# Expert hidden-state transpose in the MoE loop moved from TensorE and ScalarE to 32×32 VectorE transposes

A Trainium2 kernel in raw Bass, reviewed for correctness before it was run.

## The reference

~~~python
import jax, jax.numpy as jnp
from jax import lax
import numpy as np
D_MODEL = 1024
BATCH = 1
SEQ = 256
DEPTH = 2
CHUNK = 64
PLE_DIM = 256
EPS = 1e-6
N_EVEN = (DEPTH + 1) // 2
N_ODD = DEPTH // 2
MIX_WIDTH = D_MODEL
A_HEADS = 8
A_HEAD_DIM = MIX_WIDTH // 2 // A_HEADS
A_WIDTH = A_HEADS * A_HEAD_DIM
GMLP_BLOCK = 128
B_WIDTH = MIX_WIDTH - A_WIDTH
CONV_W = 3
AB_IN = 2 * A_WIDTH + 3 * B_WIDTH
C_HEAD_DIM = 128
C_HEADS = D_MODEL // C_HEAD_DIM
C_WIDTH = C_HEADS * C_HEAD_DIM
D_FF = ((8 * D_MODEL // 3 + 127) // 128) * 128
N_EXPERTS = 8
TOP_K = 2
E_FF = 7 * D_MODEL // 2
kernel_name = "hybrid_gmlp_shortconv_hgrn2_moe_trunk"
def rms_norm(x, g):
    xf = x.astype(jnp.float32)
    y = xf * lax.rsqrt(jnp.mean(xf * xf, axis=-1, keepdims=True) + EPS)
    return (y * g.astype(jnp.float32)).astype(x.dtype)
def layer_norm(x, g, b):
    xf = x.astype(jnp.float32)
    mu = jnp.mean(xf, axis=-1, keepdims=True)
    xc = xf - mu
    y = xc * lax.rsqrt(jnp.mean(xc * xc, axis=-1, keepdims=True) + EPS)
    return (y * g.astype(jnp.float32) + b.astype(jnp.float32)).astype(x.dtype)
def swiglu(h, w_gu, w_down):
    gate, up = jnp.split(h @ w_gu, 2, axis=-1)
    return (jax.nn.silu(gate) * up) @ w_down
def gmlp_spatial_gate(u, v, ln_g, ln_b, w_s, b_s):
    bsz, s, _ = u.shape
    nb = s // GMLP_BLOCK
    v = v.reshape(bsz, s, A_HEADS, A_HEAD_DIM)
    v = layer_norm(v, ln_g.reshape(A_HEADS, A_HEAD_DIM), ln_b.reshape(A_HEADS, A_HEAD_DIM))
    v = v.reshape(bsz, nb, GMLP_BLOCK, A_HEADS, A_HEAD_DIM)
    chunk_id = jnp.arange(GMLP_BLOCK) // CHUNK
    mask = chunk_id[None, :] <= chunk_id[:, None]
    w = jnp.where(mask[None], w_s, 0)
    f = jnp.einsum('hij,bnjhd->bnihd', w, v) + b_s.T[:, :, None]
    return u * f.reshape(bsz, s, A_WIDTH)
def causal_depthwise_conv(x, w):
    return lax.conv_general_dilated(
        x, w[:, None, :], window_strides=(1,), padding=[(CONV_W - 1, 0)],
        dimension_numbers=('NWC', 'WIO', 'NWC'), feature_group_count=x.shape[-1])
def mixer_ab(h, w_in, a_ln_g, a_ln_b, a_ws, a_bs, b_conv, w_out):
    z = h @ w_in
    u, v, xb, cg, bg = jnp.split(
        z, [A_WIDTH, 2 * A_WIDTH, 2 * A_WIDTH + B_WIDTH, 2 * A_WIDTH + 2 * B_WIDTH], axis=-1)
    ya = gmlp_spatial_gate(jax.nn.gelu(u), jax.nn.gelu(v), a_ln_g, a_ln_b, a_ws, a_bs)
    yb = bg * causal_depthwise_conv(cg * xb, b_conv)
    return jnp.concatenate([ya, yb], axis=-1) @ w_out
def hgrn2(h, w_in, lb, o_norm_g, w_out):
    bsz, s, _ = h.shape
    n = s // CHUNK
    q, f, i, g = jnp.split(h @ w_in, 4, axis=-1)
    forget = lb + (1.0 - lb) * jax.nn.sigmoid(f.astype(jnp.float32))
    log_f = jnp.log(forget)
    k = 1.0 - forget
    q = jax.nn.silu(q.astype(jnp.float32))
    i = i.astype(jnp.float32)
    def to_chunks(t):
        return t.reshape(bsz, n, CHUNK, C_HEADS, C_HEAD_DIM).transpose(1, 0, 3, 2, 4)
    causal = jnp.tril(jnp.ones((CHUNK, CHUNK), dtype=bool))
    def step(state, inp):
        qc, kc, ic, lfc = inp
        b = jnp.cumsum(lfc, axis=2)
        o_inter = jnp.einsum('bhtk,bhkv->bhtv', qc * jnp.exp(b), state)
        diff = b[:, :, :, None, :] - b[:, :, None, :, :]
        decay = jnp.exp(jnp.where(causal[:, :, None], diff, -jnp.inf))
        attn = jnp.einsum('bhtk,bhsk,bhtsk->bhts', qc, kc, decay)
        o = o_inter + jnp.einsum('bhts,bhsv->bhtv', attn, ic)
        b_last = b[:, :, -1:, :]
        k_dec = kc * jnp.exp(b_last - b)
        new_state = jnp.exp(b_last[:, :, 0, :])[..., None] * state + \
            jnp.einsum('bhsk,bhsv->bhkv', k_dec, ic)
        return new_state, o
    state0 = jnp.zeros((bsz, C_HEADS, C_HEAD_DIM, C_HEAD_DIM), jnp.float32)
    _, o = lax.scan(step, state0, (to_chunks(q), to_chunks(k), to_chunks(i), to_chunks(log_f)))
    o = o.transpose(1, 0, 3, 2, 4).reshape(bsz, s, C_HEADS, C_HEAD_DIM).astype(h.dtype)
    o = rms_norm(o, o_norm_g.reshape(C_HEADS, C_HEAD_DIM)).reshape(bsz, s, C_WIDTH)
    return (o * jax.nn.silu(g)) @ w_out
def moe_swiglu(h, w_router, b_router, w_gu, w_down):
    logits = (h @ w_router).astype(jnp.float32) + b_router.astype(jnp.float32)
    top_logit, top_idx = lax.top_k(logits, TOP_K)
    top_w = jax.nn.softmax(top_logit, axis=-1)
    gates = jnp.sum(jax.nn.one_hot(top_idx, N_EXPERTS, dtype=jnp.float32) * top_w[..., None], axis=-2)
    gates = gates.astype(h.dtype)
    out = jnp.zeros_like(h)
    for e in range(N_EXPERTS):
        out = out + gates[..., e:e + 1] * swiglu(h, w_gu[e], w_down[e])
    return out
def setup_inputs(seed: int = 0) -> dict:
    key = jax.random.key(seed)
    ks = iter(jax.random.split(key, 32))
    f32 = jnp.float32
    def nrm(shape, scale):
        return jax.random.normal(next(ks), shape, f32) * scale
    return {
        "x": nrm((BATCH, SEQ, D_MODEL), 1.0),
        "p": nrm((DEPTH, BATCH, SEQ, PLE_DIM), 1.0),
        "norm_g": 1.0 + nrm((DEPTH, 4, D_MODEL), 0.1),
        "w_in_ab": nrm((N_EVEN, D_MODEL, AB_IN), D_MODEL ** -0.5),
        "a_ln_g": 1.0 + nrm((N_EVEN, A_WIDTH), 0.1),
        "a_ln_b": nrm((N_EVEN, A_WIDTH), 0.1),
        "a_ws": nrm((N_EVEN, A_HEADS, GMLP_BLOCK, GMLP_BLOCK), GMLP_BLOCK ** -0.5),
        "a_bs": 1.0 + nrm((N_EVEN, A_HEADS, GMLP_BLOCK), 0.1),
        "b_conv": nrm((N_EVEN, CONV_W, B_WIDTH), CONV_W ** -0.5),
        "w_out_ab": nrm((N_EVEN, MIX_WIDTH, D_MODEL), MIX_WIDTH ** -0.5),
        "ffn_w_gu": nrm((N_EVEN, D_MODEL, 2 * D_FF), D_MODEL ** -0.5),
        "ffn_w_down": nrm((N_EVEN, D_FF, D_MODEL), D_FF ** -0.5),
        "w_in_c": nrm((N_ODD, D_MODEL, 4 * C_WIDTH), D_MODEL ** -0.5),
        "lb_param": nrm((DEPTH, C_WIDTH), 0.5),
        "c_onorm_g": 1.0 + nrm((N_ODD, C_WIDTH), 0.1),
        "w_out_c": nrm((N_ODD, C_WIDTH, D_MODEL), C_WIDTH ** -0.5),
        "w_router": nrm((N_ODD, D_MODEL, N_EXPERTS), D_MODEL ** -0.5),
        "b_router": nrm((N_ODD, N_EXPERTS), 0.01),
        "e_w_gu": nrm((N_ODD, N_EXPERTS, D_MODEL, 2 * E_FF), D_MODEL ** -0.5),
        "e_w_down": nrm((N_ODD, N_EXPERTS, E_FF, D_MODEL), E_FF ** -0.5),
        "ple_w_proj": nrm((DEPTH, PLE_DIM, D_MODEL), PLE_DIM ** -0.5),
        "ple_w_gate": nrm((DEPTH, D_MODEL, D_MODEL), D_MODEL ** -0.5),
    }
def reference(x, p, norm_g, w_in_ab, a_ln_g, a_ln_b, a_ws, a_bs, b_conv, w_out_ab,
              ffn_w_gu, ffn_w_down, w_in_c, lb_param, c_onorm_g, w_out_c,
              w_router, b_router, e_w_gu, e_w_down, ple_w_proj, ple_w_gate):
    sm = jax.nn.softmax(lb_param.astype(jnp.float32), axis=0)
    lower_bounds = jnp.cumsum(sm, axis=0) - sm[0:1]
    for layer in range(DEPTH):
        j = layer // 2
        hn = rms_norm(x, norm_g[layer, 0])
        if layer % 2 == 0:
            mix = mixer_ab(hn, w_in_ab[j], a_ln_g[j], a_ln_b[j], a_ws[j], a_bs[j],
                           b_conv[j], w_out_ab[j])
        else:
            mix = hgrn2(hn, w_in_c[j], lower_bounds[layer], c_onorm_g[j], w_out_c[j])
        x = x + rms_norm(mix, norm_g[layer, 1])
        hn = rms_norm(x, norm_g[layer, 2])
        if layer % 2 == 0:
            ffn = swiglu(hn, ffn_w_gu[j], ffn_w_down[j])
        else:
            ffn = moe_swiglu(hn, w_router[j], b_router[j], e_w_gu[j], e_w_down[j])
        x = x + rms_norm(ffn, norm_g[layer, 3])
        gate = jax.nn.sigmoid(x @ ple_w_gate[layer])
        x = x + gate * (p[layer] @ ple_w_proj[layer])
    return x
_drawn_inputs = setup_inputs
def setup_inputs(seed=0):
    import zlib
    import numpy as np
    out = dict(_drawn_inputs(seed))
    spreads = {}
    factors = {}
    for name, (base, spread) in spreads.items():
        noise = np.random.default_rng([zlib.crc32(name.encode()), seed]).standard_normal(out[name].shape)
        drawn = base * np.exp(spread * noise) if base else spread * noise
        out[name] = __import__('jax').numpy.asarray(drawn.astype(out[name].dtype))
    for name, factor in factors.items():
        out[name] = (out[name] * factor).astype(out[name].dtype)
    return out
~~~

## The kernel before

This version passed the check below.

Parts that the change does not touch are left out, as marked.

~~~python
from contextlib import ExitStack
import concourse.bass as bass
from concourse import mybir
ALU = mybir.AluOpType
ACT = mybir.ActivationFunctionType
AXX = mybir.AxisListType.X
F32 = mybir.dt.float32
F32R = mybir.dt.float32r
BF16 = mybir.dt.bfloat16
I32 = mybir.dt.int32
U8 = mybir.dt.uint8
P = 128
RING = 6
RAW = 3
GW = 2048
HW = GW // 2
N = 512
EPS = 1e-6
V_N00, V_N02, V_N10, V_N12, V_LB0, V_LB1, V_ABS, V_CONV, V_ON, V_COLS = 0, 8, 16, 24, 32, 40, 48, 56, 68, 76
def trunk(nc, x_d, pT_d, columns_d, norm_g, w_in_ab, a_ln_g, a_ln_b, wsT_d, w_out_ab, ffn_w_gu,
          ffn_w_down, w_in_c, c_onorm_g, w_out_c, w_router, b_router, e_w_gu, e_w_down,
          ple_w_proj, ple_w_gate, out_d):
    _, SEQ, D = x_d.shape
    T = SEQ // P
    KT = D // P
    HK = KT // 2
    FF = ffn_w_down.shape[1]
    FB = FF // 256
    E = e_w_down.shape[1]
    EF = e_w_down.shape[2]
    EU = EF // N
    ITEM = 6 * EU
    CAP = 96
    MAIN = 4 * CAP
    XTRA = T * P * 2 // (CAP + 1)
    assert 3 * CAP >= T * P
    ITEMS = E + XTRA
    HEADS, HD = 8, 128
    AH, AD = wsT_d.shape[1], a_ln_g.shape[1] // wsT_d.shape[1]
    AW = AH * AD
    G_AB = 0
    G_OUT = G_AB + 2 * 5
    G_FFN = G_OUT + 4
    G_PLE0 = G_FFN + 3 * FB
    G_INC = G_PLE0 + 5
    G_OUTC = G_INC + 16
    G_MOE = G_OUTC + 4
    assert G_MOE % RING == 0 and ITEM % RING == 0 and G_MOE % RAW == 0
    with ExitStack() as ctx:
        def sb(name, shape, dt=F32):
            return ctx.enter_context(nc.sbuf_tensor(name, shape, dt))
        def sem(name):
            return ctx.enter_context(nc.semaphore(name))
# ... lines 54 to 64 left out
        SC = sb("SC", [P, 9 * 1024 + 8])
# ... lines 66 to 86 left out
        PS = ctx.enter_context(nc.psum_tensor("PS", [P, 8, N], F32))
# ... lines 88 to 103 left out
        PAIRS = (FB - 3) // 2 - 1
# ... lines 105 to 131 left out
        ROWS = 2 * SEQ
        ybuf = nc.dram_tensor("ybuf", [ROWS + P, D], F32).ap()
        xbuf = nc.dram_tensor("xbuf", [SEQ, D], F32).ap()
# ... lines 135 to 212 left out
        GATHERED = (6, 7, 2, 5)
        Y_OUT, Y_FFN, Y_PLE0, Y_OUTC, Y_MOE, Y_PLE1 = 0, 2, 5, 7, 9, 10
        ROOT = D ** -0.5
# ... lines 216 to 226 left out
        MEANS = [("x", 0, 0), ("x", 0, 1), ("y", 0, 0), ("y", 0, 1), ("x", 1, 0), ("x", 1, 1), ("y", 1, 0), ("y", 1, 1),
# ... lines 228 to 233 left out
        def _(sp):
            def load(g, src, turns=0, first=False):
                back = RAW if g < G_MOE or first else RING
                for s in range(2):
                    part = slice(s * HW, (s + 1) * HW)
                    if g >= RAW:
                        free = lo_done if g < G_MOE or first else used
                        sp.wait_ge(free, turns * 2 * RING + (2 * (g - back) + s + 1))
                    sp.dma_start(raw_part(g, s), src[:, part]).then_inc(raw_full[raw_slot(g)][s], 16)
            for h in range(2):
# ... lines 244 to 289 left out
            def unit_down(g, e, u, turns):
                for j in range(2):
                    for s in range(2):
                        src = dn[bass.ds(e, 1), bass.ds(u * (N * D) + (2 * j + s) * P * D, P * D)]
                        sp.wait_ge(used, turns * 2 * RING + (2 * (g + j - RING) + s + 1))
                        sp.dma_start(raw_part(g + j, s), src.rearrange("e (p m) -> p (e m)", p=P)).then_inc(
                            raw_full[raw_slot(g + j)][s], 16)
# ... lines 297 to 327 left out
        def _(pool):
# ... lines 329 to 407 left out
            write_rows(last_item)
            pool.wait_ge(rows_written, last_item * 16 + 16)
            pool.wait_ge(gat_done, last_item * 2 + 4)
            pool.sem_inc(y_seen, 1)
            pool.dma_start(acc, ybuf[0:SEQ, :].rearrange("(t p) n -> p t n", p=P)).then_inc(y_loaded, 16)
            pool.dma_start(xn[:, :, :], ybuf[SEQ:ROWS, :].rearrange("(t p) n -> p t n", p=P)).then_inc(y_loaded, 16)
            pool.wait_ge(used, last_item * (EU * 2 * RING) + (2 * (G_MOE + ITEM - 4)))
            pool.sem_inc(y_seen, 1)
            pool.dma_start(gain[:, :], gains[3].broadcast_to([P, D])).then_inc(gain_full, 16)
# ... lines 417 to 419 left out
        def _(pe):
# ... lines 421 to 425 left out
            OUT, OUT_FINAL = 4, 6
# ... lines 427 to 434 left out
            def half_granule(g, pair, h, first, last, turns=0):
                for s in range(2):
                    pe.wait_ge(lo_done, turns * 2 * RING + (2 * g + s + 1))
                    for t in range(T):
                        m = part(g, s, t, pair, h, first, last)
                    m.then_inc(used, 1)
            def seg(g, pair, h, t, first, last, ready=None, closing=False, turns=0):
                if ready is not None:
                    pe.wait_ge(xT_ready, 2 * (ready + t) + h + 1)
                for s in range(2):
                    if t == 0:
                        pe.wait_ge(lo_done, turns * 2 * RING + (2 * g + s + 1))
                    m = part(g, s, t, pair, h, first, last)
                    if t == T - 1:
                        m.then_inc(used, 1)
                if closing and t == 0:
                    m.then_inc(y_half, 1)
# ... lines 452 to 532 left out
            def ffn_turn(n, b):
                pe.wait_ge(h_ready, n)
                hv = hh.rearrange("p (t q r) -> p t r q", t=T, r=2)
                for r in range(2):
                    for t in range(T):
                        c = (r * T + t) * P
                        m = pe.transpose(PS[:, 2 * (b % 2), c:c + P], hv[:, t, r, :], ident[:, :])
                m.then_inc(hT_psum, 1)
            def down_part(g, r, c, t, start, stop, turned=hT_views):
                w = slice(r * D + c * N, r * D + (c + 1) * N)
                return split_matmul(PS[:, 4 + 2 * t + c, :], turned[0][:, r * T + t, :], turned[1][:, r * T + t, :],
                                    w_hi[:, g % RING, w], w_lo[:, g % RING, w], start, stop)
            def down_half(g, r, turns=0, first=False):
                pe.wait_ge(lo_done, turns * 2 * RING + (2 * g + r + 1))
                for c in range(2):
                    for t in range(T):
                        m = down_part(g, r, c, t, first and r == 0, False)
                m.then_inc(used, 1)
            def ffn_down(g, n, turns=0, first=False):
                pe.wait_ge(hT_ready, n)
                for r in range(2):
                    down_half(g, r, turns, first)
            def ffn_last(g, n):
                pe.wait_ge(hT_ready, n)
                pe.wait_ge(lo_done, 2 * g + 2)
                for t in range(T):
                    for c in range(2):
                        for r in range(2):
                            m = down_part(g, r, c, t, False, r == 1, hT_last)
                            if t == T - 1 and c == 1:
                                m.then_inc(used, 1)
                        if not (t == T - 1 and c == 1):
                            m.then_inc(y_half, 1)
# ... lines 566 to 590 left out
            ffn_gu(G_FFN + 11, 4, PAIRS)
            pe.wait_ge(hT_ready, FB - 1)
            down_half(G_FFN + 13, 0, PAIRS)
            ffn_turn(FB, 4)
            down_half(G_FFN + 13, 1, PAIRS)
            ffn_last(G_PLE0 - 1, FB)
            def proj_half(layer, g, kk, turns=0, counts=(1, 1)):
                pe.wait_ge(lo_done, turns * 2 * RING + (2 * g + kk + 1))
                for c in range(2):
                    for t in range(T):
# ... lines 601 to 604 left out
                if counts[kk]:
                    m.then_inc(used, counts[kk])
            def ple_gate(g, stage, xt, following, final, turns=0):
                pair = OUT_FINAL if final else OUT
# ... lines 609 to 620 left out
            def proj_part(n, s):
                h = n % 2
                pe.wait_ge(lo_done, 2 * (G_INC + n) + s + 1)
                for t in range(T):
                    m = part(G_INC + n, s, t, n // 2 % 2, h, h == 0, h == 1)
                m.then_inc(used, 1)
            def proj_quarter(n, s, t):
                h = n % 2
# ... lines 629 to 631 left out
                if t == T - 1:
                    m.then_inc(used, 1)
            def turn_heads(src, signal):
                for hd in range(HEADS):
# ... lines 636 to 711 left out
            def weigh_values(t):
                pe.wait_ge(attn_ready, t + 1)
                for hd in range(HEADS):
# ... lines 715 to 717 left out
                    if t == 1:
                        m = pe.matmul(o, attx[:, hd, :], iv[:, 0, hd * HD:(hd + 1) * HD], start=False, stop=True,
                                      skip_group_check=True)
                m.then_inc(o_done, 1)
            pe.wait_ge(i_evac, 2)
# ... lines 723 to 725 left out
            for hd in range(HEADS):
                m = pe.matmul(PS[:, 6 + hd // 4, (hd % 4) * P:(hd % 4 + 1) * P], kT[:, hd, 0:P], qT[:, hd, P:SEQ],
                              start=True, stop=True, skip_group_check=True)
            m.then_inc(at_done, 1)
            seg(G_INC + 14, 1, 0, 0, True, False)
# ... lines 731 to 742 left out
            for t in range(T):
# ... lines 744 to 747 left out
                for k in range(KT):
# ... lines 749 to 752 left out
                    m = pe.matmul(PS[:, 0, t * E:(t + 1) * E], x_cols[:, t, k, :], wr[:, k, :],
                                  start=(k == 0), stop=(k == KT - 1), skip_group_check=True)
            m.then_inc(lg_done, 1)
            warm(10)
            pe.wait_ge(sel_cnt, 1)
            chosen = picked[:, :].rearrange("p (t e) -> p t e", t=T)
            pe.matmul(PS[:, 1, 0:E], before[:, :], chosen[:, 0, :], start=True, stop=True, skip_group_check=True)
            pe.matmul(PS[:, 1, E:2 * E], before[:, :], chosen[:, 1, :], start=True, stop=False, skip_group_check=True)
            pe.matmul(PS[:, 1, E:2 * E], ones[:, :], chosen[:, 0, :], start=False, stop=True,
                      skip_group_check=True).then_inc(cnt_done, 1)
            pe.matmul(PS[:, 4, 0:E], ones[:, :], chosen[:, 0, :], start=True, stop=False, skip_group_check=True)
            pe.matmul(PS[:, 4, 0:E], ones[:, :], chosen[:, 1, :], start=False, stop=True,
                      skip_group_check=True).then_inc(total_done, 1)
            def gather(quarter):
                for k in (2 * quarter, 2 * quarter + 1):
                    for t in range(T):
                        m = pe.matmul(PS[:, GATHERED[quarter], (k % 2) * P:(k % 2) * P + CAP], xn[:, t, k * P:(k + 1) * P],
                                      sel[:, t, 0:CAP], start=(t == 0), stop=(t == T - 1), skip_group_check=True)
                m.then_inc(gat_done, 1)
            def turn_sel():
                for t in range(T):
                    m = pe.matmul(PS[0:CAP, 3, t * P:(t + 1) * P], sel16[:, t, 0:CAP], ident16[:, :], start=True, stop=True,
                                  skip_group_check=True)
                m.then_inc(tsel_psum, 1)
            def turn_xg(n):
                pe.wait_ge(x_rows, n * 16)
                for k in range(KT):
                    m = pe.transpose(PS[:, 6 + k // HK, (k % HK) * P:(k % HK) * P + CAP], xg_rows[0:CAP, k * P:(k + 1) * P],
                                     ident[0:CAP, 0:CAP])
                    if k % HK == HK - 1:
                        m.then_inc(gat_done, 1)
            def turn_rows():
                for t in range(T):
                    for a in range(2):
                        for c in range(0, CAP, 32):
                            m = pe.matmul(PS[c:c + 32, 3, 0:2], sel16[:, t, c:c + 32], pick[:, t, a, :],
                                          start=(t == 0 and a == 0), stop=(t == T - 1 and a == 1), skip_group_check=True)
                m.then_inc(rows_psum, 1)
            def strips(bank, tokens, w, start, stop):
                for k in range(CAP // 32):
                    pe.matmul(PS[CAP:P, bank, k * P:(k + 1) * P], tokens[k], w[:, MAIN:N], start=start and k == 0, stop=stop,
                              skip_group_check=True)
                    m = pe.matmul(PS[32 * k:32 * (k + 1), bank, 0:MAIN], tokens[k], w[:, 0:MAIN], start=start, stop=stop,
                                  skip_group_check=True)
                return m
            def landed(g, s, turns):
                pe.wait_ge(raw_full[raw_slot(g)][s], raw_count(g, turns))
            def unit_gu(g, turns, sides=(0, 1), quarters=False):
                for side in sides:
                    for k in range(KT):
                        h, j = k // HK, k % HK
                        if quarters and j % 2 == 0:
                            pe.wait_ge((xg_act, xg_ready)[j // 2], h + 1)
                        granule = g + 2 * side + h
                        if j % 2 == 0:
                            landed(granule, j // 2, turns)
                        m = strips(side, [xe[:, k, c:c + 32] for c in range(0, CAP, 32)],
                                   raw_part(granule, j // 2)[:, j % 2 * N:(j % 2 + 1) * N], k == 0, k == KT - 1)
                        if j % 2:
                            m.then_inc(used, 1)
            def unit_turn(n):
                pe.wait_ge(h_ready, n)
                for b in range(3):
                    for a in range(0, P, 32):
                        m = pe.matmul(PS[a:a + 32, 2, b * P:(b + 1) * P], hh[:, b * P + a:b * P + a + 32], ident[:, :],
                                      start=True, stop=True, skip_group_check=True)
                m.then_inc(hT_psum, 1)
            def down_round(g, j, r, c, start, stop):
                b = 2 * j + r
                if b < 3:
                    tokens = [he[:, b * P + a:b * P + a + 32] for a in range(0, CAP, 32)]
                else:
                    tokens = [he[:, k * P + CAP:(k + 1) * P] for k in range(3)]
                return strips(4 + c, tokens, raw_part(g + j, r)[:, c * N:(c + 1) * N], start, stop)
            def unit_down(g, n, turns, first=False):
                pe.wait_ge(hT_ready, n)
                for j in range(2):
                    for r in range(2):
                        landed(g + j, r, turns)
                        for c in range(2):
                            m = down_round(g, j, r, c, first and j == 0 and r == 0, True)
                        m.then_inc(used, 1)
            def last_down(g, n, turns):
                pe.wait_ge(hT_ready, n)
                for j, r, c in ((0, 0, 0), (0, 0, 1), (0, 1, 0), (0, 1, 1), (1, 0, 0), (1, 1, 0), (1, 0, 1), (1, 1, 1)):
                    if c == 0:
                        landed(g + j, r, turns)
                    m = down_round(g, j, r, c, False, j == 1 and r == 1)
                    if c == 1:
                        m.then_inc(used, 1)
                    elif j == 1 and r == 1:
                        m.then_inc(y_half, 1)
            def item(i, last, first=False):
                if first:
                    pe.wait_ge(silu_done, FB + 1)
                    unit_gu(G_MOE + 4, 0, (0,))
                    unit_turn(FB + 1)
                else:
                    unit_gu(G_MOE + 4, i * EU, (0,))
                if last:
                    turn_sel()
                else:
                    pe.wait_ge(sel_ready, i + 3)
                    turn_rows()
                unit_gu(G_MOE + 4, i * EU, (1,))
                pe.wait_ge(y_evac, i + 1)
                unit_down(G_MOE + 8, i * EU + (FB + 1), i * EU, True)
                unit_turn(i * EU + (FB + 2))
                if not last:
                    turn_xg(i + 1)
                with pe.Fori(1, EU - 1 if last else EU) as u:
                    pe.wait_ge(go_act, i * EU + u)
                    pe.wait_ge(go_dve, i * EU + u)
                    unit_gu(G_MOE + 4, i * EU + u)
                    unit_down(G_MOE + 8, i * EU + u + (FB + 1), i * EU + u)
                    unit_turn(i * EU + u + (FB + 2))
                if last:
                    pe.wait_ge(pT_ready, 2)
                    proj_half(1, G_MOE, 0, 0, (0, 2))
                    pe.wait_ge(selT_ready, 1)
                    last_down(G_MOE + ITEM - 2, i * EU + (FB + EU), i * EU)
            warm(3)
            pe.wait_ge(xn_ready, T)
            pe.wait_ge(sel_ready, 1)
            for quarter in range(4):
                gather(quarter)
            unit_gu(G_MOE, 0, (0,), True)
            pe.wait_ge(sel_ready, 2)
            turn_rows()
            unit_gu(G_MOE, 0, (1,))
            item(0, False, True)
            pe.wait_ge(table_ready, 1)
            last_item = pe.value_load(itab[0:1, 0:1], min_val=E - 1, max_val=ITEMS - 1)
            with pe.Fori(1, last_item) as i:
                item(i, False)
            item(last_item, True)
            def scatter(t, c):
                pe.matmul(PS[:, (4, 1)[t] + c, :], selT[0:CAP, t, :], ye[0:CAP, c * N:(c + 1) * N], start=True, stop=True,
                          skip_group_check=True).then_inc(sc_done, 1)
            for c in range(2):
                pe.wait_ge(ye_act, c + 1)
# ... lines 894 to 906 left out
        def _(act):
            def hi(g, turns=0):
                for s in range(2):
                    part = slice(s * HW, (s + 1) * HW)
                    if g >= RING:
                        act.wait_ge(used, turns * 2 * RING + (2 * (g - RING) + s + 1))
                    act.wait_ge(raw_full[raw_slot(g)][s], raw_count(g, turns))
                    act.activation(w_hi[:, g % RING, part], raw_part(g, s), ACT.Copy).then_inc(hi_done, 1)
            def product(g, turns=0):
                act.wait_ge(used, turns * 2 * RING + 2 * g)
            def his(a, b):
                for g in range(a, b):
                    hi(g)
            def xT_half(t, n, v, b, final=False):
                act.wait_ge(xT_psum, 2 * T * n + 2 * t + b + 1)
                if v is None:
                    act.activation(xT_hi[:, HK * b:HK * (b + 1), t * P:(t + 1) * P],
                                   PS[:, tile_bank(t, final) + b, :].rearrange("p (k c) -> p k c", k=HK),
# ... lines 925 to 1007 left out
            def hT(n, b):
                act.wait_ge(hT_psum, n)
                act.activation(hT_hi[:, :], PS[:, b, :], ACT.Copy).then_inc(hT_act, 1)
            product(G_FFN + 2)
# ... lines 1012 to 1038 left out
            ffn_block(1, PAIRS)
            act.wait_ge(hT_psum, FB)
            act.activation(hT_last[0], PS[:, 0, :].rearrange("p (k c) -> p k c", k=HK), ACT.Copy).then_inc(hT_act, 1)
            def pT(n):
# ... lines 1043 to 1154 left out
            scale_x(0)
            square_half(1, 0)
            square_half(1, 1)
            x_columns(1)
            scale_x(1)
            for quarter in (0, 2):
                act.wait_ge(gat_done, quarter + 1)
                for k in (2 * quarter, 2 * quarter + 1):
                    m = act.activation(xe[:, k, :], PS[:, GATHERED[quarter], (k % 2) * P:(k % 2) * P + CAP], ACT.Copy,
                                       scale=vcol[:, V_N12 + k:V_N12 + k + 1])
                m.then_inc(xg_act, 1)
            act.wait_ge(lg_max, 1)
            act.activation(rt[:, 2 * E:4 * E], rt[:, 4 * E:6 * E], ACT.Exp).then_inc(lg_exp, 1)
            def xg(n):
                act.wait_ge(gat_done, n * 2 + 1)
                for k in range(HK):
                    m = act.activation(xe[:, k, :], PS[:, 6, k * P:k * P + CAP], ACT.Copy,
                                       scale=vcol[:, V_N12 + k:V_N12 + k + 1])
                m.then_inc(go_act, 1)
            def unit_silu():
                act.activation(sg[:, 0:MAIN], PS[:, 0, 0:MAIN], ACT.Silu).then_inc(silu_done, 1)
            def unit_hT(n):
                act.wait_ge(hT_psum, n)
                act.activation(he[:, :], PS[:, 2, 0:MAIN], ACT.Copy).then_inc(hT_ready, 1)
            def hi_tail(j, turns):
                for s in range(2):
                    part = slice(s * HW, (s + 1) * HW)
                    act.wait_ge(raw_full[j][s], raw_count(G_MOE + j, turns))
                    act.activation(w_hi[:, j, part], raw_part(G_MOE + j, s), ACT.Copy).then_inc(hi_done, 1)
            act.activation(wr[:, 0, 0:1], ones[:, 0:1], ACT.Silu)
            def output(g, turns):
                product(g, turns)
                halves = yo.rearrange("p (c n) -> p c n", c=2)
                act.activation(halves[0:CAP, :, 0:MAIN], PS[0:CAP, 4:6, 0:MAIN], ACT.Copy)
                for k in range(3):
                    m = act.activation(halves[32 * k:32 * (k + 1), :, MAIN:N], PS[CAP:P, 4:6, k * P:(k + 1) * P], ACT.Copy)
                m.then_inc(y_evac, 1)
            def item(i, last, first=False):
                product(G_MOE + 2, i * EU)
                unit_silu()
                if not first:
                    act.sem_inc(go_act, 1)
                    act.wait_ge(rows_written, i * 16)
                output(G_MOE + 4, i * EU)
                unit_hT(i * EU + (FB + 1))
                if last:
                    act.wait_ge(tsel_psum, 1)
                    act.activation(selT[0:CAP, :, :], PS[0:CAP, 3, 0:T * P].rearrange("p (t c) -> p t c", t=T),
                                   ACT.Copy).then_inc(selT_ready, 1)
                def unit(u, end):
                    product(G_MOE + 8, i * EU + u)
                    unit_silu()
                    if last and end is None:
                        pT(2)
                        hi_tail(0, i * EU + EU)
                    if end:
                        xg(i + 2)
                    else:
                        act.sem_inc(go_act, 1)
                    unit_hT(i * EU + u + (FB + 2))
                with act.Fori(0, EU - 2) as u:
                    unit(u, False)
                if last:
                    act.wait_ge(rank_ready, 1)
                    act.wait_ge(y_loaded, 32)
                    for t in range(T):
                        act.activation(acc[:, t, :], acc[:, t, :], ACT.Copy, scale=by_rank[:, 0, t:t + 1]).then_inc(acc_scaled, 1)
                unit(EU - 2, None if last else True)
            item(0, False, True)
            act.wait_ge(table_ready, 1)
            last_item = act.value_load(itab[0:1, 0:1], min_val=E - 1, max_val=ITEMS - 1)
            with act.Fori(1, last_item) as i:
                item(i, False)
            item(last_item, True)
            ended = last_item * EU + EU
            for j in (1, 2, 3):
                hi_tail(j, ended)
            act.wait_ge(lo_done, 2 * G_MOE + 2)
            for c in range(2):
                if c == 0:
                    act.wait_ge(y_half, Y_MOE + 1)
                else:
                    product(G_MOE, ended)
                act.activation(ye[0:CAP, c * N:c * N + MAIN], PS[0:CAP, 4 + c, 0:MAIN], ACT.Copy).then_inc(ye_act, 1)
            def square_acc(t):
                for c in range(2):
# ... lines 1241 to 1257 left out
        def _(dve):
# ... lines 1259 to 1267 left out
            def lo_half(g, s, turns=0):
                part = slice(s * HW, (s + 1) * HW)
                dve.wait_ge(hi_done, turns * 2 * RING + (2 * g + s + 1))
                dve.tensor_tensor(w_lo[:, g % RING, part], raw_part(g, s), w_hi[:, g % RING, part].bitcast(F32),
                                  ALU.subtract).then_inc(lo_done, 1)
            def lo(g, turns=0):
# ... lines 1274 to 1371 left out
            AG = T * AH
# ... lines 1373 to 1379 left out
            dve.wait_ge(xb_ready, 1)
            dve.wait_ge(used, 2 * (G_AB + 6))
            for t in range(T):
                m = dve.scalar_tensor_tensor(out=xb[:, t, :], in0=PS[:, 4 + t, :], scalar=rstd(0, t), in1=xb[:, t, :],
# ... lines 1384 to 1436 left out
            for c in range(2):
                dve.wait_ge(used, 2 * (G_OUT + 3 + c))
                weigh_psum(1, c, 1)
            stats_y(0, 1)
# ... lines 1441 to 1447 left out
            def hidden(n, b):
                dve.wait_ge(silu_done, n)
                for t in range(T):
                    cols = slice(t * 256, (t + 1) * 256)
                    m = dve.scalar_tensor_tensor(out=hh[:, cols], in0=PS[:, 2 * (b % 2) + t, 256:512], scalar=rstd(1, t),
                                                 in1=sg[:, cols], op0=ALU.mult, op1=ALU.mult)
                m.then_inc(h_ready, 1)
            def hT(n, b):
                dve.wait_ge(hT_act, n)
                dve.tensor_tensor(hT_lo[:, :], PS[:, b, :], hT_hi[:, :].bitcast(F32), ALU.subtract).then_inc(hT_ready, 1)
            hidden(1, 0)
            lo(20)
# ... lines 1460 to 1479 left out
            ffn_block(1, PAIRS)
            dve.wait_ge(hT_act, FB)
            dve.tensor_tensor(hT_last[1], PS[:, 0, :].rearrange("p (k c) -> p k c", k=HK), hT_last[0].bitcast(F32),
                              ALU.subtract).then_inc(hT_ready, 1)
            def pT(n):
                dve.wait_ge(pT_act, n)
# ... lines 1486 to 1503 left out
            weigh_psum(1, 0, 2)
            dve.wait_ge(used, 2 * G_PLE0)
            weigh_psum(1, 1, 2)
            xT(0, 2, None)
# ... lines 1508 to 1629 left out
            for c in range(2):
                dve.wait_ge(used, 2 * (G_OUTC + 2 + 2 * c))
                weigh_psum(1, c, 4)
            stats_y(2, 1)
# ... lines 1634 to 1688 left out
            def select(col):
                dve.tensor_copy(pick[:, :, 0, 0:1], row[:, :, bass.ds(col, 1)])
                dve.tensor_copy(pick[:, :, 1, 0:1], row_rank[:, :, bass.ds(col, 1)])
                dve.tensor_copy(cur[:, 0, :].unsqueeze(2), tab[0][:, :, bass.ds(col, 1)]).then_inc(cur_step, 1)
            def compare():
                for t in range(T):
                    m = dve.tensor_scalar(sel16[:, t, 0:CAP], iota_c[:, 0:CAP], cur[:, 0, t:t + 1], None, ALU.is_equal)
                m.then_inc(sel_ready, 1)
            def xg(n):
                dve.wait_ge(gat_done, n * 2 + 2)
                for j in range(HK):
                    k = HK + j
                    m = dve.tensor_scalar(xe[:, k, :], PS[:, 7, j * P:j * P + CAP], vcol[:, V_N12 + k:V_N12 + k + 1], None,
                                          ALU.mult)
                m.then_inc(go_dve, 1)
            select(1)
            dve.wait_ge(cur_step, 1)
            compare()
            def unit_hidden(n):
                dve.wait_ge(silu_done, n)
                dve.tensor_tensor(hh[:, 0:MAIN], sg[:, 0:MAIN], PS[:, 1, 0:MAIN], ALU.mult).then_inc(h_ready, 1)
            def lo_tail(j):
                for s in range(2):
                    part = slice(s * HW, (s + 1) * HW)
                    dve.wait_ge(hi_done, 2 * (G_MOE + j) + s + 1)
                    dve.tensor_tensor(w_lo[:, j, part], raw_part(G_MOE + j, s), w_hi[:, j, part].bitcast(F32),
                                      ALU.subtract).then_inc(lo_done, 1)
            def tables():
                dve.wait_ge(lg_exp, 1)
                step(dve.tensor_tensor(ex, ex, chosen, ALU.mult))
                step(dve.tensor_reduce(mx, ex.rearrange(tE, t=T), AXX, ALU.add))
                step(dve.reciprocal(mx, mx))
                step(dve.tensor_tensor(gates.rearrange(tE, t=T), ex.rearrange(tE, t=T), mx.unsqueeze(2).broadcast_to([P, T, E]),
                                       ALU.mult))
                step(dve.tensor_copy(tab[1][:, :, 1:E + 1], gates.rearrange(tE, t=T)))
                head = rt[:, 368:368 + 2 + XTRA]
                whiches = [rt[:, a:a + XTRA * E].rearrange("p (j e) -> p j e", j=XTRA) for a in (192, 128)]
                which = whiches[0]
                named = moved_at[:, 0:XTRA * E].rearrange("p (j e) -> p j e", j=XTRA)
                moved = moved_at[:, 0:XTRA * T * E].rearrange("p (j t e) -> p j t e", j=XTRA, t=T)
                ordinal = [rt[:, 112 + k * XTRA:112 + (k + 1) * XTRA] for k in range(2)]
                every = [P, XTRA, T, E]
                for k in range(2):
# ... lines 1732 to 1759 left out
                dve.tensor_copy(itab[0:1, 0:2 + XTRA], head[0:1, :]).then_inc(table_ready, 1)
            def rank_gates(last_item):
                dve.wait_ge(rows_psum, last_item + 1)
                dve.wait_ge(dst_ready, last_item + 1)
                emit(dve.tensor_copy(cur[:, 0, :].unsqueeze(2), tab[1][:, :, bass.ds(last_item + 1, 1)]))
                step(dve.tensor_tensor(part_gate, gates, rank, ALU.mult))
                step(dve.tensor_reduce(by_rank[:, 1, :], part_gate.rearrange(tE, t=T), AXX, ALU.add))
# ... lines 1767 to 1778 left out
                dve.tensor_scalar(held[0:CAP, :], PS[0:CAP, 3, 0:1], marks[0:CAP, 3:4], None, ALU.add).then_inc(rows_held, 1)
                select(i + 2)
                dve.wait_ge(cur_step, i + 2)
                compare()
            def item(i, last):
                if not last:
                    dve.wait_ge(rows_psum, i + 2)
                    dve.tensor_copy(origin[0:CAP, :], PS[0:CAP, 3, 1:2]).then_inc(src_ready, 1)
                def unit(u, end):
                    unit_hidden(i * EU + u + (FB + 2))
                    if last and end is None:
                        pT(2)
                        lo_tail(0)
                    if end:
                        xg(i + 2)
                    else:
                        dve.sem_inc(go_dve, 1)
                    if end:
                        dve.wait_ge(rows_held, i + 1)
                        dve.wait_ge(rows_written, i * 16 + 16)
                        dve.tensor_copy(dst[0:CAP, :], held[0:CAP, :]).then_inc(dst_ready, 1)
                if last:
                    rank_gates(i)
                with dve.Fori(0, EU - 2) as u:
                    unit(u, False)
                if last:
                    add_rows()
                unit(EU - 2, None if last else True)
                if not last:
                    unit_hidden(i * EU + EU + (FB + 1))
                    dve.sem_inc(go_dve, 1)
            dve.wait_ge(used, 2 * (G_MOE + 4))
            unit_hidden(FB + 1)
            next_rows(0)
            tables()
            item(0, False)
            dve.wait_ge(table_ready, 1)
            last_item = dve.value_load(itab[0:1, 0:1], min_val=E - 1, max_val=ITEMS - 1)
            with dve.Fori(1, last_item) as i:
                next_rows(i)
                item(i, False)
            item(last_item, True)
            ended = last_item * EU + EU
            for j in (1, 2, 3):
                lo_tail(j)
            dve.wait_ge(lo_done, 2 * G_MOE + 2)
            for c in range(2):
                if c == 0:
                    dve.wait_ge(y_half, Y_MOE + 1)
                else:
                    dve.wait_ge(used, ended * 2 * RING + 2 * G_MOE)
                for k in range(3):
                    m = dve.tensor_copy(ye[32 * k:32 * (k + 1), c * N + MAIN:(c + 1) * N], PS[CAP:P, 4 + c, k * P:(k + 1) * P])
                m.then_inc(ye_rest, 1)
            def add_acc(t):
                for c in range(2):
                    dve.wait_ge(sc_done, 2 * t + c + 1)
                    part = acc[:, t, c * N:(c + 1) * N]
                    dve.scalar_tensor_tensor(out=part, in0=PS[:, (4, 1)[t] + c, :], scalar=cur[:, 0, t:t + 1], in1=part,
                                             op0=ALU.mult, op1=ALU.add).then_inc(acc_done, 1)
            def weigh_acc(t):
                for c in range(2):
                    dve.wait_ge(acc_done, T + 2 * t + c + 1)
# ... lines 1842 to 1856 left out
_INS = ["x", "p", "norm_g", "w_in_ab", "a_ln_g", "a_ln_b", "a_ws", "a_bs", "b_conv", "w_out_ab", "ffn_w_gu",
        "ffn_w_down", "w_in_c", "lb_param", "c_onorm_g", "w_out_c", "w_router", "b_router", "e_w_gu", "e_w_down",
        "ple_w_proj", "ple_w_gate"]
_LAID_OUT = ["x", "pT", "columns", "norm_g", "w_in_ab", "a_ln_g", "a_ln_b", "a_wsT", "w_out_ab", "ffn_w_gu",
# ... lines 1861 to 1872 left out
def kernel(**inputs):
# ... lines 1874 to 1889 left out
    for name in _LAID_OUT:
        a = _np.ascontiguousarray(data[name])
        arrays[f"in_{name}"] = a
        args.append(nc.dram_tensor(f"in_{name}", a.shape, _mybir.dt.from_np(a.dtype), kind="ExternalInput").ap())
    out = nc.dram_tensor("out_0", inputs["x"].shape, _mybir.dt.float32, kind="ExternalOutput").ap()
# ... lines 1895 to 1898 left out
~~~

## The change

The transpose of each expert unit's hidden block `hh` into `he` previously took twelve identity matmuls into PSUM bank 2 and a ScalarE copy. It now runs on VectorE as sixteen block transposes straight from SBUF to SBUF. This frees TensorE for weight-streaming matmuls and shortens the path from `unit_hidden` to `unit_down`. A wait on `used` keeps `he` from being overwritten before the previous down projection has read it.

~~~diff
--- before.py
+++ after.py
@@ -809,15 +809,8 @@
                         m = strips(side, [xe[:, k, c:c + 32] for c in range(0, CAP, 32)],
                                    raw_part(granule, j // 2)[:, j % 2 * N:(j % 2 + 1) * N], k == 0, k == KT - 1)
                         if j % 2:
                             m.then_inc(used, 1)
-            def unit_turn(n):
-                pe.wait_ge(h_ready, n)
-                for b in range(3):
-                    for a in range(0, P, 32):
-                        m = pe.matmul(PS[a:a + 32, 2, b * P:(b + 1) * P], hh[:, b * P + a:b * P + a + 32], ident[:, :],
-                                      start=True, stop=True, skip_group_check=True)
-                m.then_inc(hT_psum, 1)
             def down_round(g, j, r, c, start, stop):
                 b = 2 * j + r
                 if b < 3:
                     tokens = [he[:, b * P + a:b * P + a + 32] for a in range(0, CAP, 32)]
@@ -845,9 +838,8 @@
             def item(i, last, first=False):
                 if first:
                     pe.wait_ge(silu_done, FB + 1)
                     unit_gu(G_MOE + 4, 0, (0,))
-                    unit_turn(FB + 1)
                 else:
                     unit_gu(G_MOE + 4, i * EU, (0,))
                 if last:
                     turn_sel()
@@ -856,17 +848,15 @@
                     turn_rows()
                 unit_gu(G_MOE + 4, i * EU, (1,))
                 pe.wait_ge(y_evac, i + 1)
                 unit_down(G_MOE + 8, i * EU + (FB + 1), i * EU, True)
-                unit_turn(i * EU + (FB + 2))
                 if not last:
                     turn_xg(i + 1)
                 with pe.Fori(1, EU - 1 if last else EU) as u:
                     pe.wait_ge(go_act, i * EU + u)
                     pe.wait_ge(go_dve, i * EU + u)
                     unit_gu(G_MOE + 4, i * EU + u)
                     unit_down(G_MOE + 8, i * EU + u + (FB + 1), i * EU + u)
-                    unit_turn(i * EU + u + (FB + 2))
                 if last:
                     pe.wait_ge(pT_ready, 2)
                     proj_half(1, G_MOE, 0, 0, (0, 2))
                     pe.wait_ge(selT_ready, 1)
@@ -1172,11 +1162,8 @@
                                        scale=vcol[:, V_N12 + k:V_N12 + k + 1])
                 m.then_inc(go_act, 1)
             def unit_silu():
                 act.activation(sg[:, 0:MAIN], PS[:, 0, 0:MAIN], ACT.Silu).then_inc(silu_done, 1)
-            def unit_hT(n):
-                act.wait_ge(hT_psum, n)
-                act.activation(he[:, :], PS[:, 2, 0:MAIN], ACT.Copy).then_inc(hT_ready, 1)
             def hi_tail(j, turns):
                 for s in range(2):
                     part = slice(s * HW, (s + 1) * HW)
                     act.wait_ge(raw_full[j][s], raw_count(G_MOE + j, turns))
@@ -1195,9 +1182,8 @@
                 if not first:
                     act.sem_inc(go_act, 1)
                     act.wait_ge(rows_written, i * 16)
                 output(G_MOE + 4, i * EU)
-                unit_hT(i * EU + (FB + 1))
                 if last:
                     act.wait_ge(tsel_psum, 1)
                     act.activation(selT[0:CAP, :, :], PS[0:CAP, 3, 0:T * P].rearrange("p (t c) -> p t c", t=T),
                                    ACT.Copy).then_inc(selT_ready, 1)
@@ -1210,9 +1196,8 @@
                     if end:
                         xg(i + 2)
                     else:
                         act.sem_inc(go_act, 1)
-                    unit_hT(i * EU + u + (FB + 2))
                 with act.Fori(0, EU - 2) as u:
                     unit(u, False)
                 if last:
                     act.wait_ge(rank_ready, 1)
@@ -1706,8 +1691,17 @@
             compare()
             def unit_hidden(n):
                 dve.wait_ge(silu_done, n)
                 dve.tensor_tensor(hh[:, 0:MAIN], sg[:, 0:MAIN], PS[:, 1, 0:MAIN], ALU.mult).then_inc(h_ready, 1)
+            def unit_turn(n, finished=None):
+                dve.wait_ge(h_ready, n)
+                if finished is not None:
+                    dve.wait_ge(used, finished)
+                for to in range(0, P, 32):
+                    for of in range(0, P, 32):
+                        m = dve.transpose(he[to:to + 32, :].rearrange("p (b c) -> p b c", c=P)[:, :, of:of + 32],
+                                          hh[of:of + 32, 0:MAIN].rearrange("p (b c) -> p b c", c=P)[:, :, to:to + 32])
+                m.then_inc(hT_ready, 1)
             def lo_tail(j):
                 for s in range(2):
                     part = slice(s * HW, (s + 1) * HW)
                     dve.wait_ge(hi_done, 2 * (G_MOE + j) + s + 1)
@@ -1796,8 +1790,9 @@
                     if end:
                         dve.wait_ge(rows_held, i + 1)
                         dve.wait_ge(rows_written, i * 16 + 16)
                         dve.tensor_copy(dst[0:CAP, :], held[0:CAP, :]).then_inc(dst_ready, 1)
+                    unit_turn(i * EU + u + (FB + 2), (i * EU + u) * (2 * RING) + 2 * (G_MOE + 10))
                 if last:
                     rank_gates(i)
                 with dve.Fori(0, EU - 2) as u:
                     unit(u, False)
@@ -1806,18 +1801,23 @@
                 unit(EU - 2, None if last else True)
                 if not last:
                     unit_hidden(i * EU + EU + (FB + 1))
                     dve.sem_inc(go_dve, 1)
+            def last_turn(i):
+                unit_turn(i * EU + (FB + 1), (i * EU - 1) * (2 * RING) + 2 * (G_MOE + 10))
             dve.wait_ge(used, 2 * (G_MOE + 4))
             unit_hidden(FB + 1)
             next_rows(0)
+            unit_turn(FB + 1)
             tables()
             item(0, False)
             dve.wait_ge(table_ready, 1)
             last_item = dve.value_load(itab[0:1, 0:1], min_val=E - 1, max_val=ITEMS - 1)
             with dve.Fori(1, last_item) as i:
                 next_rows(i)
+                last_turn(i)
                 item(i, False)
+            last_turn(last_item)
             item(last_item, True)
             ended = last_item * EU + EU
             for j in (1, 2, 3):
                 lo_tail(j)
~~~

## The check

The check is the build for the chip, then a run in the instruction-level simulator with its race detector on. The run must end, and the outputs must be finite and agree with the reference within bounds. The ways it can end:

A. it passes
B. a data race: two accesses to the same memory (SBUF, PSUM or DRAM) that nothing orders, a PSUM bank conflict among them
C. a semaphore race: a wait that different increments can meet, or an increment or clear that is not ordered with a wait and can change what the wait sees
D. deadlock or hang: instructions wait on each other for ever, whether the build finds the cycle, the simulator stops, or the run times out
E. NaN or inf turns up in an output or on the way
F. wrong values: finite, but they differ from the reference by more than the check allows
G. a read of memory that was never written or still holds another tile's data, or an access out of bounds
H. the build refuses the kernel: no space, an operand or instruction that the hardware rules do not allow, or a check of the builder such as low-precision accumulation
I. the chip stops the program with an error

## The review, before the run

**Layout of the new transpose.** The old path gave `he[p, b*P+c] = hh[c, b*P+p]`. The new one writes `he[to+i, b*P+of+j]` from `hh[of+j, b*P+to+i]`, which is the same map. Each call handles three 32×32 blocks through a [32, 3, 32] view. All 128 rows of `hh[:, 0:MAIN]` are written by `unit_hidden`, so nothing unwritten is read. Both operands appear to be fp32. The 3-D view given to `dve.transpose` is the only build doubt.

**`he` reuse.** `unit_turn(i*EU+u+FB+2, ...)` waits for `used >= (i*EU+u)*12 + 2*(G_MOE+10)`. That is the count after `unit_down` of turn `i*EU+u`, the last reader of the old `he`. `last_turn(i)` uses turn `i*EU-1`, which is also right. Safe.

**`hh` on one engine.** The read after write is covered by `dve.wait_ge(h_ready, n)`. The next `unit_hidden` overwrites `hh` behind the transposes in VectorE order. Acceptable.

**`hT_ready` counts.** There is one increment per `unit_turn`: FB+1, then six per item, then one per `last_turn`. These match every `pe.wait_ge(hT_ready, n)`. Safe.

**Deadlock.** `unit_turn` in `unit(u)` needs down(u), which needs the previous `hT_ready`. `next_rows(i)` needs `rows_psum` from the preceding item. No cycle.

**Waits that disappeared with PE `unit_turn`.** `pe.wait_ge(h_ready, n)` did more than guard `hh`. It also told TensorE that `unit_silu` had read bank 0 and `unit_hidden` had read bank 1, so the next `unit_gu` could overwrite both.

- Item 0 start: `pe.wait_ge(silu_done, FB + 1)` covers bank 0. `sel_ready >= 3` comes from `compare()` after `unit_hidden(FB+1)` and covers bank 1. Safe.
- Inside the Fori: `go_act` and `go_dve` at `i*EU+u` stand in for it. Most are raised by a bare `act.sem_inc(go_act, 1)` or `dve.sem_inc(go_dve, 1)`. The Trainium skill (PSUM — Partial Sum Buffer) says an increment on a sequencer-only instruction can fire before earlier engine work completes. This cover is weak.
- Start of item i ≥ 1: there is no cover for bank 0. With EU = 7, iteration u = 6 of item 0 waits for `go_act >= 6`, which is the `xg(2)` increment. It then computes unit 0 of item 1 into banks 0 and 1. `unit_down` there waits for `hT_ready >= FB+7`, the hidden state of item 0's unit 6. PE then enters item 1 and takes the `else` branch, `unit_gu(G_MOE + 4, i * EU, (0,))`, whose first matmul starts bank 0 afresh.

On ScalarE, item 1 does `product(G_MOE + 2, i * EU)` and then `unit_silu()`, which reads `PS[:, 0, 0:MAIN]` and raises `silu_done` to FB+8. It then raises `go_act` to 7. PE never waits for 7; its next `go_act` wait is for 8, at u = 1, after bank 0 has been overwritten.

The only waits inside that `unit_gu` are `landed`. They follow DMA loads gated by `used`, which PE itself increments. `sel_ready >= i+3` comes after side 0. So nothing orders ScalarE's read of bank 0 before PE's write. The old loop's closing `unit_turn((i+1)*EU+FB+1)` supplied exactly that order.

`last_item` is at least E-1 = 7, so this is reached several times. In the last item `turn_sel()` has no wait either. Bank 1 against `unit_hidden`, and `sg` between `unit_hidden` and the next `unit_silu`, are then exposed too.

In time, a whole `unit_down` separates the read from the write. The values would probably be right, but a detector that follows semaphores should report the pair.

**Other banks.** Bank 3 (`turn_rows`, `turn_sel`), banks 4 and 5 (`y_evac`) and banks 6 and 7 (`go_*` through `xg`) keep their earlier ordering.

**Numerics.** A transpose is a copy; no change expected.

**Least trusted place.** The `else` branch at the start of PE's `item`, bank 0.

Chances: A 7%, B 82%, C 1%, D 1%, E 0.5%, F 2%, G 1%, H 5%, I 0.5%.

Forecast: B

## The result

The version failed with a data race.

~~~text
PsumBankConflict: PSUM bank conflict (core 0): PE WRITE(PS) and the earlier DVE READ(PS) both use PSUM bank 1, partitions 96-127, and nothing orders them: the earlier instruction is DVE instruction #532 and engine PE is only synchronized with DVE instructions through #531. Two engines may not access one 2048-byte PSUM bank within the same 32-partition quadrant at the same time, reads included and whether or not their bytes overlap (here partitions 0-127 on DVE and 96-127 on PE): the bank is one single-ported RAM per partition and the hardware does not arbitrate. On trn2 the NEFF runs to completion and NRT reports TRAINIUM_NC_ERROR_TYPE_PSUM_COLLISION (NRT_EXEC_COMPLETED_WITH_ERR, code 1004), a colliding read can return corrupted data and a colliding Activation or DVE write is mostly dropped; measured for every pairing of a PE write, an Activation read or write and a DVE read or write in one block, clean across quadrants and across banks. Order the two with a semaphore wait, or put them on different banks. (neuron-cc's scheduler fences such pairs, in a pass concourse does not run; Tile serializes the accesses to each PSUM bank.)
Prior Instruction I-7276 : DVE TensorTensor wait:S[silu_done]>=R[DVE_tmp_7273] out=[dt.float32@junk_set+512:[[1024, 128], [1, 384]]] in=[dt.float32@junk_set:[[1024, 128], [1, 384]], dt.float32@PS_set+512:[[4096, 128], [1, 384]]] op=AluOpType.mult  update:S[h_ready]++1
Current Instruction I-4290 :  PE Matmult wait:S[raw_full0a]>=R[PE_tmp_4287] out=[dt.float32@PS_set+393728:[[4096, 32], [1, 128]]] in=[dt.float32@raw_set+384:[[6144, 128], [1, 128]], dt.float32@gain_set:[[1024, 128], [1, 32]]] start_tensor_calc=True stop_tensor_calc=False tile_size=(128, 32) tile_position=(0, 96) 
~~~

## The repair

A later version passed the same check. Against the failing version:

~~~diff
--- before.py
+++ after.py
@@ -834,32 +834,36 @@
                     if c == 1:
                         m.then_inc(used, 1)
                     elif j == 1 and r == 1:
                         m.then_inc(y_half, 1)
             def item(i, last, first=False):
                 if first:
                     pe.wait_ge(silu_done, FB + 1)
                     unit_gu(G_MOE + 4, 0, (0,))
                 else:
+                    pe.wait_ge(h_ready, i * EU + (FB + 1))
                     unit_gu(G_MOE + 4, i * EU, (0,))
                 if last:
                     turn_sel()
                 else:
                     pe.wait_ge(sel_ready, i + 3)
                     turn_rows()
+                if first:
+                    pe.wait_ge(h_ready, FB + 1)
                 unit_gu(G_MOE + 4, i * EU, (1,))
                 pe.wait_ge(y_evac, i + 1)
                 unit_down(G_MOE + 8, i * EU + (FB + 1), i * EU, True)
                 if not last:
                     turn_xg(i + 1)
                 with pe.Fori(1, EU - 1 if last else EU) as u:
                     pe.wait_ge(go_act, i * EU + u)
                     pe.wait_ge(go_dve, i * EU + u)
+                    pe.wait_ge(h_ready, i * EU + u + (FB + 1))
                     unit_gu(G_MOE + 4, i * EU + u)
                     unit_down(G_MOE + 8, i * EU + u + (FB + 1), i * EU + u)
                 if last:
                     pe.wait_ge(pT_ready, 2)
                     proj_half(1, G_MOE, 0, 0, (0, 2))
                     pe.wait_ge(selT_ready, 1)
                     last_down(G_MOE + ITEM - 2, i * EU + (FB + EU), i * EU)
             warm(3)
             pe.wait_ge(xn_ready, T)
@@ -1685,18 +1689,19 @@
                     k = HK + j
                     m = dve.tensor_scalar(xe[:, k, :], PS[:, 7, j * P:j * P + CAP], vcol[:, V_N12 + k:V_N12 + k + 1], None,
                                           ALU.mult)
                 m.then_inc(go_dve, 1)
             select(1)
             dve.wait_ge(cur_step, 1)
             compare()
             def unit_hidden(n):
                 dve.wait_ge(silu_done, n)
+                dve.wait_ge(hT_ready, n - 1)
                 dve.tensor_tensor(hh[:, 0:MAIN], sg[:, 0:MAIN], PS[:, 1, 0:MAIN], ALU.mult).then_inc(h_ready, 1)
             def unit_turn(n, finished=None):
                 dve.wait_ge(h_ready, n)
                 if finished is not None:
                     dve.wait_ge(used, finished)
                 for to in range(0, P, 32):
                     for of in range(0, P, 32):
                         m = dve.transpose(he[to:to + 32, :].rearrange("p (b c) -> p b c", c=P)[:, :, of:of + 32],
                                           hh[of:of + 32, 0:MAIN].rearrange("p (b c) -> p b c", c=P)[:, :, to:to + 32])
~~~

## Which parts matter

Each of these was run through the same check:

- the repair without its part at lines 849 to 849 (from `unit_gu(G_MOE + 4, i * EU, (1,))`) of the failing version: passed the check
- only the part of the repair at lines 857 to 857 (from `unit_gu(G_MOE + 4, i * EU + u)`) of the failing version: failed with a data race ("RaceCondition: Single-core race (core 0) / WRITE(junk) without proper synchronization with prior op READ(junk) which is DVE instruction #533, but this WRITE is only synchronized with DVE instructions through #532. / Prior Instruction I-7287 : DVE StreamTranspose wait:S[used]>=R[DVE_tmp_7284] out=[dt.float32@he_set:[[384, 32], [128, 3], [1, 32]]] in=[dt.float32@junk_set+512:[[1024, 32], [128, 3], [1, 32]]] ")
- the repair without its part at lines 843 to 843 (from `unit_gu(G_MOE + 4, i * EU, (0,))`) of the failing version: failed with a data race ("PsumBankConflict: PSUM bank conflict (core 0): PE WRITE(PS) and the earlier Activation READ(PS) both use PSUM bank 0, partitions 96-127, and nothing orders them: the earlier instruction is Activation instruction #353 and engine PE is only synchronized with Activation instructions through #352. Two engines may not access one 2048-byte PSUM bank within the same 32-partition quadrant at the same time, reads included and whether or not their bytes overlap (here partitions 0-127 on Activation and 96-127 on PE): the bank is one single-ported RAM per partition ")
- the repair without its part at lines 1694 to 1694 (from `dve.tensor_tensor(hh[:, 0:MAIN], sg[:, 0:MAIN], PS[:, 1, 0:MAIN], ALU.`) of the failing version: failed with a data race ("RaceCondition: Single-core race (core 0) / WRITE(junk) without proper synchronization with prior op READ(junk) which is DVE instruction #533, but this WRITE is only synchronized with DVE instructions through #532. / Prior Instruction I-7290 : DVE StreamTranspose wait:S[used]>=R[DVE_tmp_7287] out=[dt.float32@he_set:[[384, 32], [128, 3], [1, 32]]] in=[dt.float32@junk_set+512:[[1024, 32], [128, 3], [1, 32]]] ")
- only the part of the repair at lines 843 to 843 (from `unit_gu(G_MOE + 4, i * EU, (0,))`) of the failing version: failed with a data race, as before
- only the part of the repair at lines 849 to 849 (from `unit_gu(G_MOE + 4, i * EU, (1,))`) of the failing version: failed with a data race, as before

## Why

**The lost order.** The deleted PE `unit_turn` began with `pe.wait_ge(h_ready, n)`. Besides guarding `hh`, that wait told TensorE that `unit_hidden` had finished reading bank 1, and through `silu_done` that `unit_silu` had finished reading bank 0. After the change, `go_act`, `go_dve`, `hT_ready` and the `landed` waits on weight loads are all that is left inside the PE loop.

**The reported pair.** In the PE loop, trip u waits `pe.wait_ge(go_dve, i * EU + u)`. For most units that count comes from the bare `dve.sem_inc(go_dve, 1)`, which follows `unit_hidden` in `unit`. The Trainium skill's page "PSUM — Partial Sum Buffer" says a sequencer-only increment can fire while earlier engine work is still in flight, so it does not prove that `unit_hidden` completed. Trip u's `unit_gu` then starts side 1 on bank 1 afresh. The last earlier `hT_ready` wait, in the previous `unit_down`, covers only the previous hidden block.

The addresses fit. `PS_set+393728` is 96·4096 + 512: partition 96, bank 1, column 0. With `raw_set+384`, 32 columns from `gain_set` and `start_tensor_calc=True`, it is the first matmul of `strips` at k = 0 on side 1. The DVE instruction is the multiply in `unit_hidden`, #532, and PE is ordered only through #531.

Bank 0 is not reported first, although side 0 is written earlier. The likely reason is that `unit_hidden` waits on `silu_done` before the bare increment can issue, so `go_dve` does carry the ScalarE read.

**The repair.**
- Line 857, `pe.wait_ge(h_ready, i * EU + u + (FB + 1))`, waits for the increment attached to the multiply itself. Alone, it replaces the bank 1 report with a different race, so it removes the reported fault. The repair without it was not run.
- The line before 1694, `dve.wait_ge(hT_ready, n - 1)`, cures a second fault. The sixteen transposes read `hh`, and the next `unit_hidden` overwrites it. Formerly ScalarE waited on `hT_psum` before its next `unit_silu`, so `silu_done` carried that order to VectorE. Without this line the check reports a write to `junk` against the read by #533, the first transpose after #532.
- Line 843, `pe.wait_ge(h_ready, i * EU + (FB + 1))`, cures a third fault. At the head of every item but the first, PE starts bank 0 behind no wait but `landed`, since the previous item's closing `unit_turn` went. Without this line the check reports ScalarE's read of bank 0, #353.
- Line 849 is not needed: the repair passes without it. `sel_ready` at item 0, raised by `compare()` after `unit_hidden(FB + 1)`, apparently already covers bank 1 there.

Lines 843 and 849, each alone, leave the failure as it was. The three lines that matter wait on increments attached to the work itself, so they restore order rather than quiet the check.

**Not settled.** The report does not name the trip or the item. What gives PE order through #531 is also open: it could be `hT_ready`, or the origin copy by way of `src_ready` and `x_rows`, whose Pool code is left out.

## On a chip

It could do harm: the tool message and the skill page on PSUM say a TensorE write meeting a VectorE read in one bank and quadrant ends with status 1004 and can corrupt the read. By the code, 48 side-0 matmuls (8 k steps of 6) precede the first bank 1 write, so the two may often miss each other, but nothing guarantees it. No chip run is shown, for this pair or for the `hh` overwrite.

## The review in hindsight

The letter was right, and so was the deciding step: the list of what `pe.wait_ge(h_ready, n)` had protected besides `hh`. The place it singled out, bank 0 at the head of `item`, is a genuine fault, as the run without line 843 shows. It is not the one reported first.

The first one lay in the bullet above it. The review wrote "This cover is weak" about the bare increments inside the loop and moved on. Splitting by bank would have finished it: `unit_hidden` waits on `silu_done` before `dve.sem_inc(go_dve, 1)`, so bank 0 has some cover there, while nothing shows that the multiply reading bank 1 is complete.

One step was wrong: "`unit_hidden` overwrites `hh` behind the transposes in VectorE order. Acceptable." It assumed that program order on one engine is enough. The code has `dve.wait_ge(h_ready, n)` between the multiply and the transposes, which shows that same-engine order is spelled out here, and there was no counterpart before the next overwrite.

## What to carry to other kernels

When a stage moves to another engine, list every order its waits supplied, by bank and by buffer, not only the data it passed on. An increment on a bare semaphore instruction shows that earlier work was issued, not finished, unless its engine has first waited for that work or drained; a wait that frees a PSUM bank needs an increment that cannot fire before the reading instruction completes, such as one attached to it. Check what orders the reuse of a buffer by one engine too: here the race detector refused a VectorE overwrite behind VectorE reads. After the first race is found, keep looking, since two more stood behind this one.
